# A change to a kernel

A Trainium2 kernel in Tile. Each change is traced through the code before it is run; then its result is given, and at the end why.

## The inputs

From the reference program:

~~~python
D_MODEL = 2048
BATCH = 1
SEQ = 256
DEPTH = 2
DEC_BATCH = 1
DEC_SEQ = 32
PAST_LEN = 256
CHUNK = 64
N_AB_LAYERS = (DEPTH + 1) // 2
N_ATT_LAYERS = DEPTH // 2
RMS_EPS = 1e-6
MIX_WIDTH = D_MODEL
H_RET = 4
DV_RET = MIX_WIDTH // 2 // H_RET
DK_RET = DV_RET
H_GLA = 4
DV_GLA = MIX_WIDTH // 2 // H_GLA
DK_GLA = DV_GLA // 2
GLA_GATE_RANK = 16
GLA_GATE_TAU = 16.0
ROPE_BASE = 10000.0
AB_SPLIT = (H_RET * DK_RET, H_RET * DK_RET, H_RET * DV_RET, H_RET * DV_RET,
            H_GLA * DK_GLA, H_GLA * DK_GLA, H_GLA * DV_GLA, H_GLA * DV_GLA, GLA_GATE_RANK)
AB_IN_WIDTH = 2 * H_RET * DK_RET + 2 * H_RET * DV_RET + 2 * H_GLA * DK_GLA + 2 * H_GLA * DV_GLA + GLA_GATE_RANK
H_ATT = 16
DH_ATT = MIX_WIDTH // H_ATT
LEFT_CHUNKS = 8
MAX_REL = 256
NEG_INF = -1e30
D_FF = 5632
CONV_W = 3
kernel_name = "hybrid_streaming_retention_gla_chunkattn_convffn_step"
~~~

The reference program's inputs, by name, type and shape:

~~~text
x_prompt: float32 [1, 256, 2048]
x_sample: float32 [1, 32, 2048]
state_ret: float32 [1, 1, 4, 256, 256]
state_gla: float32 [1, 1, 4, 128, 256]
cache_attn_k: float32 [1, 1, 256, 16, 128]
cache_attn_v: float32 [1, 1, 256, 16, 128]
state_ffn_conv: float32 [2, 1, 2, 5632]
norm_mix_g: float32 [2, 2048]
w_in_ab: float32 [1, 2048, 7184]
gla_gate_w2: float32 [1, 16, 512]
gla_gate_b: float32 [1, 512]
ret_norm_g: float32 [1, 256]
gla_norm_g: float32 [1, 256]
w_out_ab: float32 [1, 2048, 2048]
w_qkv_att: float32 [1, 2048, 6144]
rel_bias_att: float32 [1, 16, 513]
w_out_att: float32 [1, 2048, 2048]
norm_ffn_g: float32 [2, 2048]
w_ffn_up: float32 [2, 2048, 11264]
ffn_conv_w: float32 [2, 3, 5632]
ffn_conv_b: float32 [2, 5632]
w_ffn_down: float32 [2, 5632, 2048]
norm_final_g: float32 [2048]
~~~

## The kernel

This version passes the check below.

~~~python
import numpy as np
import concourse.bass as bass
from concourse import mybir
F32 = mybir.dt.float32
F32R = mybir.dt.float32r
U32 = mybir.dt.uint32
AF = mybir.ActivationFunctionType
ALU = mybir.AluOpType
PSUM = bass.MemoryType.PSUM
P = 128
D = 2048
KD = D // P
TP = 256
TS = 32
T = TP + TS
FF = 5632
NF = FF // P
HALF = NF // 2
EPS = 1e-6
H_RET = 4
H_GLA = 4
H_ATT = 16
RANK = 16
N_FIRST = 2
WCH = 8
LEVELS = (128, 64, 32, 16, 8, 4, 2)
RELW = 2 * 256 + 1 + TS
NEG = -1e30
GRP = P // TS
KEPT = 2 * GRP
QUARTER = [slice(i * TS, (i + 1) * TS) for i in range(GRP)]
QA, KA, VA, GA, QB, KB, VB, GB = 0, 8, 16, 24, 32, 36, 40, 48
class Trunk:
    def __init__(self, tc, a, ctx):
        self.tc, self.nc, self.a = tc, tc.nc, a
        pool = lambda name, bufs, **kw: ctx.enter_context(tc.tile_pool(name=name, bufs=bufs, **kw))
        self.cp = pool("const", 1)
        self.wp = pool("wts", 4)
        self.sp = pool("small", 2)
        self.acc_ps = pool("acc", 4, space=PSUM)
        self.mm_ps = pool("mm", 4, space=PSUM)
    def const(self, name, shape, dt=F32, src=None, eng=None):
        t = self.cp.tile(shape, dt, name=name, tag=name)
        if src is not None:
            (eng or self.nc.gpsimd).dma_start(t, src)
        return t
    def weights(self, src, n, lo=False):
        nc = self.nc
        w = self.wp.tile([P, WCH, P], F32, name="w", tag="w", bufs=4)[:, :n, :]
        h = self.wp.tile([P, WCH, P], F32R, name="wh", tag="wh", bufs=3)[:, :n, :]
        l = self.wp.tile([P, WCH, P], F32R, name="wl", tag="wl", bufs=3)[:, :n, :]
        nc.sync.dma_start(w, src)
        nc.scalar.copy(h, w)
        nc.vector.tensor_tensor(l, w, h.bitcast(F32), op=ALU.subtract)
        return h, l
    def project(self, src, xh, xl, nk, k0=0, chunks=None, part=None, ps=None):
        if ps is None:
            ps = self.acc_ps.tile([P, 512], F32, name="acc", tag="acc")[:, :T]
        chunks = chunks or range(0, nk, WCH)
        for c in chunks if part is None else chunks[part : part + 1]:
            n = min(WCH, nk - c)
            h, l = self.weights(src[:, k0 + c : k0 + c + n, :], n)
            for j in range(n):
                first, last = c == chunks[0] and j == 0, c == chunks[-1] and j == n - 1
                self.passes(ps, h[:, j, :], l[:, j, :], xh[c + j], xl[c + j], first, last)
        return ps
    def input_product(self, w):
        return self.project(w, self.xh, self.xl, KD)
    def passes(self, ps, h, l, xh, xl, first, last):
        nc = self.nc
        nc.tensor.matmul(ps, lhsT=h, rhs=xh, start=first, stop=False)
        nc.tensor.matmul(ps, lhsT=h, rhs=xl, start=False, stop=False)
        nc.tensor.matmul(ps, lhsT=l, rhs=xh, start=False, stop=last)
    def first_products(self, src, xw, lo_h):
        nc = self.nc
        ps = [self.acc_ps.tile([P, 512], F32, name="acc", tag="acc")[:, :T] for _ in range(N_FIRST + 1)]
        cuts = (0, 1, 2, 4, 6, 8, 10, 12, 14, 16)
        for _ in range(10):
            nc.tensor.matmul(self.mm()[:, :P], lhsT=self.ones, rhs=self.ones, start=True, stop=True)
        for c, (i, j) in enumerate(zip(cuts, cuts[1:])):
            n = j - i
            nc.sync.dma_start(xw[:, i:j, :], src[:, i:j, :])
            w = xw[:, i:j, T : T + N_FIRST * P].rearrange("p k (o m) -> p k o m", o=N_FIRST)
            wlo = xw[:, i:j, T + N_FIRST * P :]
            lo = lo_h[:, i:j, :]
            tile = lambda tag: self.wp.tile([P, WCH, P], F32R, name=tag, tag=tag, bufs=3)[
                :, : N_FIRST * n, :
            ].rearrange("p (k o) m -> p k o m", o=N_FIRST)
            h, l = tile("wh"), tile("wl")
            for k in range(i, j):
                self.gain_in(k, 0)
                if k == i:
                    if c:
                        nc.scalar.copy(h, w)
                    else:
                        nc.vector.tensor_copy(h, w)
                    nc.vector.tensor_tensor(l, w, h.bitcast(F32), op=ALU.subtract)
                    nc.gpsimd.tensor_copy(lo[:, :, :RANK], wlo)
                    nc.gpsimd.tensor_tensor(
                        lo[:, :, RANK : 2 * RANK], wlo, lo[:, :, :RANK].bitcast(F32), op=ALU.subtract
                    )
                first, last = k == 0, k == KD - 1
                at = k - i
                for o in range(N_FIRST):
                    nc.tensor.matmul(ps[o], lhsT=h[:, at, o, :], rhs=self.xh[k], start=first, stop=False)
                for o in range(N_FIRST):
                    nc.tensor.matmul(ps[o], lhsT=h[:, at, o, :], rhs=self.xl[k], start=False, stop=False)
                for o in range(N_FIRST):
                    nc.tensor.matmul(ps[o], lhsT=l[:, at, o, :], rhs=self.xh[k], start=False, stop=last)
                nc.tensor.matmul(ps[-1], lhsT=lo[:, at, :], rhs=self.xh[k], start=first, stop=False)
                nc.tensor.matmul(ps[-1], lhsT=lo[:, at, :], rhs=self.xl[k], start=False, stop=last)
            if j == 12:
                self.first_square(xw[:, :, :T], 0)
        return ps
    def first_squares(self, x):
        nc = self.nc
        for c in range(4, KD, 4):
            self.first_square(x, c)
            nc.vector.tensor_tensor(x[:, 0:4, :], x[:, 0:4, :], x[:, c : c + 4, :], op=ALU.add)
        nc.vector.tensor_tensor(x[:, 0:2, :], x[:, 0:2, :], x[:, 2:4, :], op=ALU.add)
        nc.vector.tensor_tensor(x[:, 0, :], x[:, 0, :], x[:, 1, :], op=ALU.add)
        self.ssq = x[:, 0, :]
    def first_square(self, x, c):
        self.nc.scalar.activation(x[:, c : c + 4, :], x[:, c : c + 4, :], AF.Square)
    def mm(self):
        return self.mm_ps.tile([P, 512], F32, name="mm", tag="mm")
    def split(self, h, l, v):
        self.nc.scalar.copy(h, v)
        self.nc.vector.tensor_tensor(l, v, h.bitcast(F32), op=ALU.subtract)
    def rsqrt(self, out, ms_ps, inv_n, p=P, n=T, tag="rs"):
        nc = self.nc
        v = self.sp.tile([p, n], F32, name="rv", tag=tag + "v", bufs=1)
        s = self.sp.tile([p, n], F32, name="rsq", tag=tag + "s", bufs=1)
        y = self.sp.tile([p, n], F32, name="ry", tag=tag + "y", bufs=1)
        nc.vector.tensor_scalar(v, ms_ps, inv_n, EPS, op0=ALU.mult, op1=ALU.add)
        nc.scalar.activation(s, v, AF.Sqrt)
        nc.vector.reciprocal(y, s)
        nc.vector.tensor_tensor(s, y, y, op=ALU.mult)
        nc.vector.scalar_tensor_tensor(s, s, -0.5, v, op0=ALU.mult, op1=ALU.mult)
        nc.vector.scalar_tensor_tensor(out, s, 1.5, y, op0=ALU.add, op1=ALU.mult)
    def norm_in(self, k, n):
        self.gain_in(k, n)
        self.square_in(k)
    def gain_in(self, k, n):
        nc = self.nc
        g = self.gains[:, n, k : k + 1]
        nc.scalar.activation(self.xh[k], self.x[k], AF.Copy, scale=g)
        nc.vector.scalar_tensor_tensor(
            self.xl[k], self.x[k], g, self.xh[k].bitcast(F32), op0=ALU.mult, op1=ALU.subtract
        )
    def square_in(self, k, apart=False):
        nc = self.nc
        if apart:
            self.sq_last = self.sp.tile([P, T], F32, name="sql", tag="sq", bufs=2)
            nc.scalar.activation(self.sq_last, self.x[k], AF.Square)
        elif k == 0:
            self.ssq = self.sp.tile([P, T], F32, name="ssq", tag="ssq", bufs=2)
            nc.scalar.activation(self.ssq, self.x[k], AF.Square)
        else:
            sq = self.sp.tile([P, T], F32, name="sq", tag="sq", bufs=2)
            nc.scalar.activation(sq, self.x[k], AF.Square)
            nc.vector.tensor_tensor(self.ssq, self.ssq, sq, op=ALU.add)
    def norm_stat(self):
        self.nc.scalar.copy(self.R, self.norm_spread(self.norm_sums()))
    def norm_sums(self):
        nc = self.nc
        m = T // 3
        ps = self.mm()
        parts = [self.ssq] + ([self.sq_last] if self.sq_last is not None else [])
        for t in range(3):
            for i, x in enumerate(parts):
                nc.tensor.matmul(
                    ps[:m, t : t + 1], lhsT=x[:, t * m : (t + 1) * m], rhs=self.ones[:, :1],
                    start=i == 0, stop=i == len(parts) - 1,
                )
        r = self.sp.tile([m, 3], F32, name="rn", tag="rn", bufs=1)
        self.rsqrt(r, ps[:m, :3], 1.0 / D, m, 3, "rn")
        d = self.sp.tile([m, 3, m], F32, name="rd", tag="rd", bufs=1)
        nc.vector.tensor_tensor(
            d,
            self.ident[:m, None, :m].to_broadcast([m, 3, m]),
            r[:, :, None].to_broadcast([m, 3, m]),
            op=ALU.mult,
        )
        return d
    def norm_spread(self, d):
        nc = self.nc
        m = T // 3
        ps = self.mm()[:, :T]
        for t in range(3):
            nc.tensor.matmul(
                ps[:, t * m : (t + 1) * m], lhsT=self.ones[:m, :], rhs=d[:, t, :], start=True, stop=True
            )
        return ps
    def run(self, ctx):
        nc, a = self.nc, self.a
        self.xh = [self.const(f"xh{k}", [P, T], F32R) for k in range(KD)]
        self.xl = [self.const(f"xl{k}", [P, T], F32R) for k in range(KD)]
        self.bh_all = self.const("bh", [P, KD, T], F32R)
        self.bl_all = self.const("bl", [P, KD, T], F32R)
        self.bh = [self.bh_all[:, k, :] for k in range(KD)]
        self.bl = [self.bl_all[:, k, :] for k in range(KD)]
        self.R = self.const("R", [P, T])
        self.ones = self.const("ones", [P, P])
        nc.vector.memset(self.ones, 1.0)
        self.gains = self.const("gains", [P, 5, KD], F32, a["gains"], nc.scalar)
        self.sq_last = None
        with self.tc.tile_pool(name="in", bufs=1) as pool:
            sums = self.start(pool)
        with self.tc.tile_pool(name="ab", bufs=1) as pool:
            self.ab_mixer(pool, *sums)
        with self.tc.tile_pool(name="x", bufs=1) as xp:
            x = xp.tile([P, KD * T + 24], F32, name="x", tag="x")[:, : KD * T].rearrange("p (k t) -> p k t", t=T)
            self.x = [x[:, k, :] for k in range(KD)]
            for k in range(0, KD, 4):
                nc.sync.dma_start(x[:, k : k + 4, :], a["xT"][:, k : k + 4, :])
            self.out_proj(a["w_out_ab"], 1, (WCH, 0))
            with self.tc.tile_pool(name="f0", bufs=2) as pool:
                self.ffn(pool, 0, 2, x)
            with self.tc.tile_pool(name="c", bufs=2) as pool:
                self.chain(
                    self.att_heads(pool), 3,
                    lambda: self.out_start(a["w_out_att"], (0, WCH), 2),
                )
            self.out_proj(a["w_out_att"], 3, (0, WCH))
            with self.tc.tile_pool(name="f1", bufs=2) as pool:
                self.ffn(pool, 1, 4, x)
    def chain(self, heads, front, tail):
        for _ in range(front):
            next(heads[0])
        for h, n in zip(heads, heads[1:] + [None]):
            for i in range(front):
                if n is not None:
                    next(n)
                elif i == 0:
                    tail()
                next(h, None)
    def out_start(self, w, chunks, n):
        self.started = [self.project(w[m], self.bh, self.bl, KD, chunks=chunks, part=0) for m in range(n)]
    def start(self, pool):
        nc, a = self.nc, self.a
        w = a["w_in"]
        nc.scalar.activation(self.R[:, :1], self.ones[:, :1], AF.Sqrt)
        xw = self._one(pool, "xw", [P, KD, T + N_FIRST * P + RANK])
        x_in = xw[:, :, :T]
        self.x = [x_in[:, k, :] for k in range(KD)]
        lo_h = self._one(pool, "lo_h", [P, KD, P], None, F32R)
        nc.gpsimd.memset(lo_h.bitcast(F32)[:, :, 2 * RANK :], 0.0)
        k0, q0, lo_ps = self.first_products(a["x_first"], xw, lo_h)
        self.ident = self.const("ident", [P, P], F32, a["ident"], nc.sync)
        v0 = self.input_product(w[VB])
        self.first_squares(x_in)
        d = self.norm_sums()
        v1 = self.mm()[:, :T]
        second = lambda part: self.project(w[VB + 1], self.xh, self.xl, KD, chunks=(0, WCH), part=part, ps=v1)
        second(0)
        nc.scalar.copy(self.R, self.norm_spread(d))
        return k0, q0, v0, lo_ps, second
    def out_proj(self, w, n, chunks):
        for m in range(KD):
            if m < len(self.started):
                ps = self.project(w[m], self.bh, self.bl, KD, chunks=chunks, part=1, ps=self.started[m])
            else:
                ps = self.project(w[m], self.bh, self.bl, KD, chunks=chunks)
            self.nc.vector.tensor_tensor(self.x[m], self.x[m], ps, op=ALU.add)
            self.norm_in(m, n)
        self.norm_stat()
    def ffn(self, pool, layer, n, x_all):
        nc, a = self.nc, self.a
        bh = self.bh + [self._one(pool, f"bh{k}", [P, T], None, F32R) for k in range(KD, HALF)]
        bl = self.bl + [self._one(pool, f"bl{k}", [P, T], None, F32R) for k in range(KD, HALF)]
        convp = self._one(pool, "convp", [P, NF, 4], a["convp"][:, layer])
        hist = self._one(pool, "hist", [P, NF, 2], a["hist"][:, layer])
        conv_out = self._one(pool, "conv_out", [P, NF, 4])
        gps = [self._one(pool, f"gp{i}", [P, T + 4]) for i in range(3)]
        for gp in gps:
            nc.gpsimd.memset(gp[:, 0:2], 0.0)
        up, down = a["w_ffn_up"][layer], a["w_ffn_down"][layer]
        last = layer == 1
        for half in range(2):
            for fl in range(HALF):
                f = half * HALF + fl
                g = self.input_product(up[f])
                u = self.input_product(up[NF + f])
                gp = gps[f % 3]
                nc.gpsimd.tensor_copy(gp[:, TP + 2 : TP + 4], hist[:, f, :])
                nc.vector.tensor_tensor(gp[:, 2 : TP + 2], g[:, :TP], self.R[:, :TP], op=ALU.mult)
                nc.vector.tensor_tensor(gp[:, TP + 4 :], g[:, TP:], self.R[:, TP:], op=ALU.mult)
                nc.gpsimd.tensor_copy(conv_out[:, f, 0:2], gp[:, TP : TP + 2])
                nc.gpsimd.tensor_copy(conv_out[:, f, 2:4], gp[:, T + 2 : T + 4])
                cw = convp[:, f, :]
                W = T + 2
                gc = pool.tile([P, W], F32, name="gc", tag="gc")
                nc.vector.tensor_scalar(gc, gp[:, 0:W], cw[:, 0:1], cw[:, 3:4], op0=ALU.mult, op1=ALU.add)
                for w in (1, 2):
                    nc.vector.scalar_tensor_tensor(
                        gc, gp[:, w : w + W], cw[:, w : w + 1], gc, op0=ALU.mult, op1=ALU.add
                    )
                s = pool.tile([P, W], F32, name="sg", tag="sg")
                nc.scalar.activation(s, gc, AF.Silu)
                v = pool.tile([P, T], F32, name="v", tag="v")
                nc.vector.tensor_tensor(v, u, self.R, op=ALU.mult)
                nc.vector.tensor_tensor(v[:, :TP], v[:, :TP], s[:, :TP], op=ALU.mult)
                nc.vector.tensor_tensor(v[:, TP:], v[:, TP:], s[:, TP + 2 :], op=ALU.mult)
                self.split(bh[fl], bl[fl], v)
            if last and half == 1:
                nc.scalar.activation(self.R[:, :1], self.R[:, :1], AF.Sqrt)
            if half == 1:
                nc.gpsimd.dma_start(a["conv_out"][:, layer], conv_out)
            for m in range(KD):
                ps = self.project(down[m], bh, bl, HALF, half * HALF)
                nc.vector.tensor_tensor(self.x[m], self.x[m], ps, op=ALU.add)
                if half == 1:
                    if last:
                        self.square_in(m, m == KD - 1)
                        nc.scalar.activation(self.x[m], self.x[m], AF.Copy, scale=self.gains[:, n, m : m + 1])
                    else:
                        self.norm_in(m, n)
        if not last:
            self.norm_stat()
            return
        R = self.norm_spread(self.norm_sums())
        y = pool.tile([P, KD, T], F32, name="y", tag="y", bufs=1)
        cuts = (0, 1, 4, 8, 12, 16)
        for i, j in zip(cuts, cuts[1:]):
            nc.vector.tensor_tensor(
                y[:, i:j, :], x_all[:, i:j, :], R[:, None, :].to_broadcast([P, j - i, T]), op=ALU.mult
            )
            nc.sync.dma_start(a["yT"][:, i:j, :], y[:, i:j, :])
    def parted(self, pool, ps, name, sample, scale=None, bufs=None):
        nc = self.nc
        z = pool.tile([P, TP], F32, name=name, tag=name, bufs=bufs)
        for out, c in ((z, slice(0, TP)), (sample, slice(TP, T))):
            if scale is None:
                nc.vector.tensor_tensor(out, ps[:, c], self.R[:, c], op=ALU.mult)
            else:
                nc.vector.scalar_tensor_tensor(out, ps[:, c], scale, self.R[:, c], op0=ALU.mult, op1=ALU.mult)
        return z
    def gate(self, pool, w, i, sample):
        return self.parted(pool, self.input_product(w), f"gz{i}", sample, bufs=1)
    def head_out(self, pool, o, gates, hd, g):
        nc = self.nc
        sq = pool.tile([P, TP], F32, name="hsq", tag="hsq", bufs=1)
        sq2 = pool.tile([P, TP], F32, name="hsq2", tag="hsq2", bufs=1)
        nc.scalar.activation(sq, o[0], AF.Square)
        nc.scalar.activation(sq2, o[1], AF.Square)
        nc.vector.tensor_tensor(sq, sq, sq2, op=ALU.add)
        ps = self.mm()[:, :TP]
        nc.tensor.matmul(ps, lhsT=self.ones, rhs=sq, start=True, stop=True)
        rstd = pool.tile([P, TP], F32, name="hr", tag="hr", bufs=2)
        self.rsqrt(rstd, ps, 1.0 / 256, P, TP)
        for i in range(2):
            z = gates[i]
            nc.scalar.activation(z, z, AF.Silu)
            on = pool.tile([P, TP], F32, name="on", tag="on", bufs=2)
            nc.vector.scalar_tensor_tensor(on, o[i], g[:, i : i + 1], rstd, op0=ALU.mult, op1=ALU.mult)
            nc.vector.tensor_tensor(on, on, z, op=ALU.mult)
            self.split(self.bh[2 * hd + i][:, :TP], self.bl[2 * hd + i][:, :TP], on)
    def to_tokens(self, pool, feats, name, width, scale=None, bufs=1):
        nc = self.nc
        out = pool.tile([P, 2, width], F32, name=name, tag=name, bufs=bufs)
        for t in range(2):
            ps = self.mm()
            for i, f in enumerate(feats):
                nc.tensor.transpose(ps[:, i * P : (i + 1) * P], f[:, t * P : (t + 1) * P], self.ident)
            if scale is None:
                nc.scalar.copy(out[:, t, :], ps[:, :width])
            else:
                nc.vector.tensor_scalar(out[:, t, :], ps[:, :width], scale[:, t : t + 1], None, op0=ALU.mult)
        return out
    def sample_tokens(self, pool, x, n, name, scale=None):
        nc = self.nc
        ps = self.mm()[:, : n * P]
        for i in range(n):
            nc.tensor.transpose(ps[:, i * P : (i + 1) * P], x[:, i * P : (i + 1) * P], self.ident)
        out = pool.tile([P, n * P], F32, name=name, tag=name, bufs=1)
        if scale is None:
            nc.scalar.copy(out, ps)
        else:
            nc.vector.tensor_scalar(out, ps, scale, None, op0=ALU.mult)
        return out
    def sample_sum(self, pool, own, vt, qs, st):
        nc = self.nc
        po = self.mm()[:, :256]
        nc.tensor.matmul(po, lhsT=own, rhs=vt, start=True, stop=False, skip_group_check=True)
        n = qs.shape[1]
        for j in range(n):
            for c, s in zip(QUARTER, st):
                nc.tensor.matmul(
                    po[c], lhsT=qs[:, j, c], rhs=s[:, j * 256 : (j + 1) * 256], start=False, stop=j == n - 1, skip_group_check=True
                )
        o = pool.tile([P, 256], F32, name="os", tag="os", bufs=1)
        ms = pool.tile([P, 1], F32, name="oms", tag="oms", bufs=1)
        nc.scalar.activation(o, po, AF.Square, accum_out=ms)
        self.rsqrt(ms, ms, 1.0 / 256, P, 1, "rt")
        nc.vector.tensor_scalar(o, po, ms, None, op0=ALU.mult)
        return o
    def sample_out(self, pool, o, z, g, first):
        nc = self.nc
        ps = self.mm()[:, :256]
        for i in range(2):
            nc.tensor.transpose(ps[:, i * P : (i + 1) * P], o[:, i * P : (i + 1) * P], self.ident)
        z = z.rearrange("p i h t -> p i (h t)")
        nc.scalar.activation(z, z, AF.Silu)
        for i in range(2):
            on = pool.tile([P, P], F32, name="ons", tag="ons", bufs=2)
            nc.vector.scalar_tensor_tensor(
                on, ps[:, i * P : (i + 1) * P], g[:, i : i + 1], z[:, i, :], op0=ALU.mult, op1=ALU.mult
            )
            heads = slice(first + i, first + 2 * GRP, 2)
            self.split(
                self.bh_all[:, heads, TP:], self.bl_all[:, heads, TP:], on.rearrange("p (h t) -> p h t", h=GRP)
            )
    def reversed(self, ps, prompt, sample):
        nc = self.nc
        nc.vector.tensor_tensor(prompt[:, ::-1], ps[:, :TP], self.R[:, :TP], op=ALU.mult)
        nc.vector.tensor_tensor(sample[:, ::-1], ps[:, TP:], self.R[:, TP:], op=ALU.mult)
    def scaled(self, pool, ps, name, scale=None, bufs=None):
        nc = self.nc
        z = pool.tile([P, T], F32, name=name, tag=name, bufs=bufs)
        if scale is None:
            nc.vector.tensor_tensor(z, ps, self.R, op=ALU.mult)
        else:
            nc.vector.scalar_tensor_tensor(z, ps, scale, self.R, op0=ALU.mult, op1=ALU.mult)
        return z
    def ab_mixer(self, pool, k0, q0, v0, lo_ps, second):
        nc, a = self.nc, self.a
        w = a["w_in"]
        one = lambda name, shape, src=None, dt=F32: self._one(pool, name, shape, src, dt)
        sums = one("sums", [P, H_GLA, T])
        keep = pool.tile([P, T], F32, name="keep", tag="rx", bufs=2)
        nc.gpsimd.memset(keep, 1.0)
        for t in (0, P, TP):
            nc.gpsimd.memset(keep[:, t : t + 1], 0.0)
        masks = one("masks", [P, 7, 64], a["masks"], U32)
        eyem = self.ident.bitcast(U32)
        w2 = pool.tile([P, 512], F32, name="w2", tag="rst", bufs=GRP)[: 2 * RANK + 1]
        nc.gpsimd.dma_start(w2, a["w2"])
        lo = pool.tile([P, T], F32, name="lo", tag="rx", bufs=2)[: 2 * RANK + 1]
        nc.vector.memset(lo, 1.0)
        nc.vector.tensor_tensor(lo[: 2 * RANK], lo_ps[: 2 * RANK], self.R[: 2 * RANK], op=ALU.mult)
        hg = one("hg", [P, 2, 2], a["hg"])
        def gates():
            for h in range(H_GLA):
                ps = self.mm()[:, :T]
                nc.tensor.matmul(ps, lhsT=w2[:, h * P : (h + 1) * P], rhs=lo, start=True, stop=True)
                x = pool.tile([P, T], F32, name="sp", tag="rx", bufs=2)
                nc.scalar.activation(x, ps, AF.Softplus, scale=-1.0)
                nc.vector.tensor_tensor_scan(sums[:, h, :], keep, x, 0.0, op0=ALU.mult, op1=ALU.subtract)
        bd = one("bd", [P, GRP], a["bd"])
        four = lambda name, n: one(name, [P, n, GRP, TS])
        g4 = {x: four(f"g{x}4", n) for x, n in (("k", 1), ("q", 1), ("v", 2), ("z", 2))}
        r4 = {x: four(f"r{x}4", 2) for x in "kqvz"}
        gst, rst = [], []
        gla_sample = self.gla_sample(pool, g4, gst, sums, bd, hg[:, 1, :])
        ret_sample = self.ret_sample(pool, r4, rst, hg[:, 0, :])
        late = {}
        def ret(hd):
            if hd == 0:
                late["cos"], late["sin"] = one("cosR", [P, T], a["cos"]), one("sinR", [P, T], a["sin"])
                for t in late.values():
                    nc.gpsimd.tensor_tensor(t, t, self.R, op=ALU.mult)
                late["kdec"] = one("kdec", [P, H_RET, 2], a["kdec"])
            aside = {0: gla_sample, H_RET - 1: ret_sample}.get(hd, iter(()))
            yield from self.ret_head(pool, hd, w, late["cos"], late["sin"], late["kdec"], hg, r4, rst, aside)
        heads = [
            self.gla_head(pool, hd, w, sums, masks, eyem, hg, g4, gst, (k0, q0, v0, gates, second) if hd == 0 else None)
            for hd in range(H_GLA)
        ] + [ret(hd) for hd in range(H_RET)]
        self.chain(heads, 2, lambda: self.out_start(a["w_out_ab"], (WCH, 0), 3))
    def _one(self, pool, name, shape, src=None, dt=F32):
        t = pool.tile(shape, dt, name=name, tag=name, bufs=1)
        if src is not None:
            self.nc.gpsimd.dma_start(t, src)
        return t
    def gla_head(self, pool, hd, w, sums, masks, eyem, hg, s4, sts, first):
        nc, a = self.nc, self.a
        k = first[0] if first else self.input_product(w[KB + hd])
        k = self.parted(pool, k, "k0", s4["k"][:, 0, hd, :])
        q = first[1] if first else self.input_product(w[QB + hd])
        q = self.parted(pool, q, "q0", s4["q"][:, 0, hd, :], P**-0.5)
        yield
        v = first[2] if first else self.input_product(w[VB + 2 * hd])
        v = [self.parted(pool, v, "v0", s4["v"][:, 0, hd, :])]
        if first:
            first[3]()
        v1 = first[4](1) if first else self.input_product(w[VB + 2 * hd + 1])
        v.append(self.parted(pool, v1, "v1", s4["v"][:, 1, hd, :]))
        gate = lambda i: self.gate(pool, w[GB + 2 * hd + i], i, s4["z"][:, i, hd, :])
        z = [gate(0)] if first else []
        st = pool.tile([P, 256], F32, name="gst", tag="gst", bufs=GRP)
        nc.gpsimd.dma_start(st, a["state_gla"][hd])
        sts.append(st)
        E = pool.tile([P, 9, TP], F32, name="E", tag="E", bufs=1)
        b = sums[:, hd, :TP]
        for i, l in enumerate(LEVELS):
            self.to_middle(E[:, i, :], b, l)
            if i == 1:
                self.decay(E[:, 0:2, :], E[:, 0:2, :])
        self.decay(E[:, 2:7, :], E[:, 2:7, :])
        self.decay(E[:, 7, P:], b[:, P:])
        for out, n, end in ((E[:, 7, :P], 0, P), (E[:, 8, P:], P, TP)):
            nc.vector.tensor_tensor(out, b[:, end - 1 : end].to_broadcast([P, P]), b[:, n:end], op=ALU.subtract)
            self.decay(out, out)
        z.append(gate(len(z)))
        vt = self.to_tokens(pool, v, "vt", 256, bufs=2)
        pT = [pool.tile([P, TP - t * P], F32, name=f"pT{t}", tag=f"pT{t}") for t in range(2)]
        for x in pT:
            nc.gpsimd.memset(x[:, :P], 0.0)
        sc = [self.mm(), self.mm()]
        for i, l in enumerate(LEVELS):
            qk = pool.tile([P, TP], F32, name="qk", tag="qk", bufs=3)
            self.decayed(qk, k, q, E[:, i, :], l)
            for t in range(2):
                x = qk[:, t * P : (t + 1) * P]
                rhs = _halves(x, l)[:, :, 1, :]
                nc.tensor.matmul(sc[t][:, i * 64 : (i + 1) * 64], lhsT=x, rhs=rhs, start=True, stop=True)
        for t in range(2):
            for i, l in enumerate(LEVELS):
                self.merge(pT[t][:, :P], masks[:, i, :], sc[t][:, i * 64 : (i + 1) * 64], l)
        qk = pool.tile([P, TP], F32, name="qk", tag="qk", bufs=3)
        nc.vector.tensor_tensor(qk[:, :P], k[:, :P], E[:, 7, :P], op=ALU.mult)
        nc.vector.tensor_tensor(qk[:, P:], q[:, P:], E[:, 7, P:], op=ALU.mult)
        ps = self.mm()[:, : 3 * P]
        nc.tensor.matmul(ps[:, :P], lhsT=qk[:, :P], rhs=qk[:, P:], start=True, stop=True)
        for t in range(2):
            c = slice(t * P, (t + 1) * P)
            nc.tensor.matmul(ps[:, P + t * P : 2 * P + t * P], lhsT=k[:, c], rhs=q[:, c], start=True, stop=True)
        nc.scalar.copy(pT[0][:, P:], ps[:, :P])
        for t in range(2):
            nc.vector.copy_predicated(pT[t][:, :P], eyem, ps[:, P + t * P : 2 * P + t * P])
        if not first:
            z.append(gate(1))
        o = self.prompt_sum(pool, vt, (pT[0], pT[1][:, :P]))
        kf = pool.tile([P, TP], F32, name="kf", tag="kf", bufs=1)
        nc.vector.tensor_scalar(kf[:, :P], qk[:, :P], E[:, 7, TP - 1 : TP], None, op0=ALU.mult)
        nc.vector.tensor_tensor(kf[:, P:], k[:, P:], E[:, 8, P:], op=ALU.mult)
        kft = self.to_tokens(pool, [kf], "kt", P)
        ps = self.mm()[:, :256]
        for t in range(2):
            nc.tensor.matmul(ps, lhsT=kft[:, t, :], rhs=vt[:, t, :], start=t == 0, stop=t == 1)
        so = pool.tile([P, 256], F32, name="so", tag="so", bufs=1)
        nc.scalar.copy(so, ps)
        nc.gpsimd.dma_start(a["gla_out"][hd, :, 0, :], so)
        yield
        self.head_out(pool, o, z, 4 + hd, hg[:, 1, :])
    def to_middle(self, out, b, l):
        n = b.shape[-1]
        x, e = _halves(b, l), _halves(out, l)
        mid = x[:, :, 0, l // 2 - 1 : l // 2].to_broadcast([P, n // l, l // 2])
        self.nc.vector.tensor_tensor(e[:, :, 0, :], mid, x[:, :, 0, :], op=ALU.subtract)
        self.nc.vector.tensor_tensor(e[:, :, 1, :], x[:, :, 1, :], mid, op=ALU.subtract)
    def decay(self, out, x):
        self.nc.scalar.activation(out, x, AF.Exp, scale=1.0 / 16.0)
    def decayed(self, out, k, q, e, l):
        for s, src in ((0, k), (1, q)):
            self.nc.vector.tensor_tensor(
                _halves(out, l)[:, :, s, :], _halves(src, l)[:, :, s, :], _halves(e, l)[:, :, s, :], op=ALU.mult
            )
    def merge(self, out, mask, scores, l):
        blocks = lambda x: x.rearrange("p (b h) -> p b h", h=l // 2)
        self.nc.vector.copy_predicated(_halves(out, l)[:, :, 1, :], blocks(mask), blocks(scores))
    def prompt_sum(self, pool, vt, pT):
        nc = self.nc
        o = []
        for i in range(2):
            c = slice(i * P, (i + 1) * P)
            po = self.mm()[:, :TP]
            nc.tensor.matmul(po, lhsT=vt[:, 0, c], rhs=pT[0], start=True, stop=False)
            nc.tensor.matmul(po[:, P:], lhsT=vt[:, 1, c], rhs=pT[1], start=False, stop=True)
            ob = pool.tile([P, TP], F32, name=f"o{i}", tag=f"o{i}", bufs=2)
            nc.scalar.copy(ob, po)
            o.append(ob)
        return o
    def gla_sample(self, pool, s4, st, sums, bd, g):
        nc, a = self.nc, self.a
        masks = self._one(pool, "masks4", [P, 5 * 16 + TS], a["masks4"], U32)
        k, q = [s4[x].rearrange("p o h t -> p (o h t)") for x in "kq"]
        levels = LEVELS[2:]
        E = pool.tile([P, 9 * TP], F32, name="E", tag="E", bufs=1).rearrange("p (l t) -> p l t", t=P)
        b, qk, kf, qs = E[:, 7, :], E[:, 8:13, :], E[:, 13, :], E[:, 14:15, :]
        each = lambda x: x.rearrange("p (h t) -> p h t", h=GRP)
        nc.vector.tensor_copy(each(b), sums[:, :, TP:])
        for i, l in enumerate(levels):
            self.to_middle(E[:, i, :], b, l)
        nc.vector.tensor_tensor(
            each(E[:, 6, :]), each(b)[:, :, TS - 1 :].to_broadcast([P, GRP, TS]), each(b), op=ALU.subtract
        )
        self.decay(E[:, 0:5, :], E[:, 0:5, :])
        self.decay(E[:, 5, :], b)
        self.decay(E[:, 6, :], E[:, 6, :])
        yield
        for i, l in enumerate(levels):
            self.decayed(qk[:, i, :], k, q, E[:, i, :], l)
        nc.vector.tensor_tensor(qs[:, 0, :], q, E[:, 5, :], op=ALU.mult)
        nc.vector.tensor_tensor(kf, k, E[:, 6, :], op=ALU.mult)
        yield
        sc = self.mm()[:, : 5 * 16 + TS]
        for i, l in enumerate(levels):
            for c in QUARTER:
                x = qk[:, i, c]
                nc.tensor.matmul(
                    sc[c, i * 16 : (i + 1) * 16], lhsT=x, rhs=_halves(x, l)[:, :, 1, :], start=True, stop=True
                )
        for c in QUARTER:
            nc.tensor.matmul(sc[c, 5 * 16 :], lhsT=k[:, c], rhs=q[:, c], start=True, stop=True)
        vt = self.sample_tokens(pool, s4["v"].rearrange("p i h t -> p (i h t)"), 2, "vt4")
        kt = self.sample_tokens(pool, kf, 1, "kt4")
        pS = pool.tile([P, TS], F32, name="pS4", tag="pS4", bufs=1)
        nc.gpsimd.memset(pS, 0.0)
        for i, l in enumerate(levels):
            at = slice(i * 16, (i + 1) * 16)
            self.merge(pS, masks[:, at], sc[:, at], l)
        nc.vector.copy_predicated(pS, masks[:, 5 * 16 :], sc[:, 5 * 16 :])
        own = pool.tile([P, GRP, TS], F32, name="own4", tag="own4", bufs=1)
        nc.vector.tensor_tensor(
            own,
            pS[:, None, :].to_broadcast([P, GRP, TS]),
            bd[:, :, None].to_broadcast([P, GRP, TS]),
            op=ALU.mult,
        )
        yield
        o = self.sample_sum(pool, own.rearrange("p h t -> p (h t)"), vt, qs, st)
        ps = [self.mm()[:, :256] for _ in range(GRP)]
        for h, c in enumerate(QUARTER):
            nc.tensor.matmul(ps[h], lhsT=kt[c, :], rhs=vt[c, :], start=True, stop=True)
        for h in range(GRP):
            last = E[:, 5, (h + 1) * TS - 1 : (h + 1) * TS]
            nc.vector.scalar_tensor_tensor(st[h], st[h], last, ps[h], op0=ALU.mult, op1=ALU.add)
            nc.gpsimd.dma_start(a["gla_out"][h, :, 1, :], st[h])
        yield
        self.sample_out(pool, o, s4["z"], g, 2 * H_RET)
    def ret_head(self, pool, hd, w, cosR, sinR, kdec, hg, s4, sts, aside):
        nc, a = self.nc, self.a
        dec = pool.tile([P, 384], F32, name="dec", tag="dec")
        nc.gpsimd.dma_start(dec, a["dec"][hd])
        st = pool.tile([P, 2, 256], F32, name="rst", tag="rst", bufs=GRP)
        nc.gpsimd.dma_start(st, a["state_ret"][hd])
        sts.append(st.rearrange("p j v -> p (j v)"))
        def rope(base, name):
            z = [self.input_product(w[base + 2 * hd + i]) for i in range(2)]
            out = [pool.tile([P, TP], F32, name=f"{name}{i}", tag=f"{name}{i}") for i in range(2)]
            for i, op in ((0, ALU.subtract), (1, ALU.add)):
                x, y = [pool.tile([P, T], F32, name="rx", tag="rx", bufs=2) for _ in range(2)]
                nc.vector.tensor_tensor(x, z[i], cosR, op=ALU.mult)
                nc.vector.tensor_tensor(y, z[1 - i], sinR, op=ALU.mult)
                nc.vector.tensor_tensor(out[i], x[:, :TP], y[:, :TP], op=op)
                nc.vector.tensor_tensor(s4[name][:, i, hd, :], x[:, TP:], y[:, TP:], op=op)
            return out
        k = rope(KA, "k")
        if hd == 0:
            next(aside, None)
        q = rope(QA, "q")
        if hd == 0:
            next(aside, None)
        yield
        v = [
            self.parted(pool, self.input_product(w[VA + 2 * hd + i]), f"v{i}", s4["v"][:, i, hd, :])
            for i in range(2)
        ]
        kt = self.to_tokens(pool, k, "kt", 256, kdec[:, hd, :])
        ps = self.mm()[:, : 3 * P]
        for i in range(2):
            nc.tensor.matmul(ps[:, :TP], lhsT=k[i][:, :P], rhs=q[i], start=i == 0, stop=i == 1)
        for i in range(2):
            nc.tensor.matmul(ps[:, TP:], lhsT=k[i][:, P:], rhs=q[i][:, P:], start=i == 0, stop=i == 1)
        pT = pool.tile([P, 3 * P], F32, name="pT0", tag="pT0")
        nc.vector.tensor_tensor(pT, ps, dec, op=ALU.mult)
        next(aside, None)
        gate = lambda i: self.gate(pool, w[GA + 2 * hd + i], i, s4["z"][:, i, hd, :])
        z = [gate(0)]
        vt = self.to_tokens(pool, v, "vt", 256, bufs=2)
        next(aside, None)
        z.append(gate(1))
        o = self.prompt_sum(pool, vt, (pT[:, :TP], pT[:, TP:]))
        next(aside, None)
        so = pool.tile([P, 2, 256], F32, name="so", tag="so", bufs=1)
        for i in range(2):
            c = slice(i * P, (i + 1) * P)
            ps = self.mm()[:, :256]
            for t in range(2):
                nc.tensor.matmul(ps, lhsT=kt[:, t, c], rhs=vt[:, t, :], start=t == 0, stop=t == 1)
            nc.scalar.copy(so[:, i, :], ps)
        nc.gpsimd.dma_start(a["ret_out"][hd, :, 0], so)
        yield
        self.head_out(pool, o, z, hd, hg[:, 0, :])
        next(aside, None)
    def ret_sample(self, pool, s4, st, g):
        nc, a = self.nc, self.a
        qdec = self._one(pool, "qdec", [P, P], a["qdec"])
        dec = self._one(pool, "dec4", [P, P], a["dec4"])
        kdec = self._one(pool, "kdec4", [P, 1], a["kdec4"])
        k, q, v = [s4[x].rearrange("p i h t -> p i (h t)") for x in "kqv"]
        qs = pool.tile([P, 2, P], F32, name="qs4", tag="qsr", bufs=1)
        nc.vector.tensor_tensor(qs, q, qdec[:, None, :].to_broadcast([P, 2, P]), op=ALU.mult)
        sc = self.mm()[:, :TS]
        for j in range(2):
            for c in QUARTER:
                nc.tensor.matmul(
                    sc[c], lhsT=k[:, j, c], rhs=q[:, j, c], start=j == 0, stop=j == 1, skip_group_check=True
                )
        own = pool.tile([P, GRP, TS], F32, name="own4", tag="own4", bufs=1)
        nc.vector.tensor_tensor(
            own, sc[:, None, :].to_broadcast([P, GRP, TS]), dec.rearrange("p (h t) -> p h t", h=GRP), op=ALU.mult
        )
        flat = lambda x: x.rearrange("p i n -> p (i n)")
        kt = self.sample_tokens(pool, flat(k), 2, "ktr", kdec)
        vt = self.sample_tokens(pool, flat(v), 2, "vt4")
        yield
        o = self.sample_sum(pool, own.rearrange("p h t -> p (h t)"), vt, qs, st)
        yield
        ps = [self.mm() for _ in range(GRP)]
        for j in range(2):
            for h, c in enumerate(QUARTER):
                nc.tensor.matmul(
                    ps[h][:, j * 256 : (j + 1) * 256], lhsT=kt[c, j * P : (j + 1) * P], rhs=vt[c, :],
                    start=True, stop=True,
                )
        for h in range(GRP):
            decay = float(np.float32(np.exp(TS * np.log1p(-(2.0 ** (-5.0 - h))))))
            nc.vector.scalar_tensor_tensor(st[h], st[h], decay, ps[h], op0=ALU.mult, op1=ALU.add)
            nc.gpsimd.dma_start(a["ret_out"][h, :, 1], st[h].rearrange("p (j v) -> p j v", j=2))
        yield
        self.sample_out(pool, o, s4["z"], g, 0)
    def att_heads(self, pool):
        bd = self._one(pool, "bd", [P, GRP], self.a["bd"])
        heads = []
        for g in range(H_ATT // GRP):
            v4 = []
            kept = []
            for i in range(GRP):
                last = self.att_sample(pool, g, kept, v4, bd) if i == GRP - 1 else iter(())
                heads.append(self.att_head(pool, g * GRP + i, kept, v4, last))
        return heads
    def att_head(self, pool, hd, kept, v4, sample):
        nc, a = self.nc, self.a
        w = a["w_qkv"]
        scale = P**-0.5
        X = mybir.AxisListType.X
        k = pool.tile([P, T + TP], F32, name="ak", tag="ak", bufs=KEPT)
        vc = pool.tile([P, 2, P], F32, name="vc", tag="vc", bufs=KEPT)
        nc.gpsimd.dma_start(k[:, T:], a["cache_k"][hd])
        nc.gpsimd.dma_start(vc, a["cache_v"][hd])
        bias = pool.tile([P, TP], F32, name="bias", tag="bias")
        rel = a["rel"]
        nc.gpsimd.dma_start(bias, bass.AP(rel.tensor, rel.offset + hd * RELW + 256 - 127, [[1, P], [1, TP]]))
        nc.gpsimd.memset(bias[:64, :64], NEG)
        q = self.scaled(pool, self.input_product(w[hd]), "aq", scale, bufs=KEPT)
        self.reversed(self.input_product(w[16 + hd]), k[:, :TP], k[:, TP:T])
        nc.gpsimd.dma_start(a["k_out"][hd], k[:, :T])
        kept.append((q, k, vc))
        yield
        if not v4:
            v4.append(pool.tile([P, GRP, TS], F32, name="av4", tag="av4"))
        v = pool.tile([P, TP], F32, name="av", tag="av")
        self.reversed(self.input_product(w[32 + hd]), v, v4[0][:, hd % GRP, :])
        nc.gpsimd.dma_start(a["v_out"][hd], v)
        yield
        ps = self.mm()
        nc.tensor.matmul(ps[:, :P], lhsT=q[:, :P], rhs=k[:, P:TP], start=True, stop=True)
        nc.tensor.matmul(ps[:, P:384], lhsT=q[:, P:TP], rhs=k[:, :TP], start=True, stop=True)
        vt = pool.tile([P, 2, P], F32, name="avt", tag="avt")
        pv = self.mm()
        nc.tensor.transpose(pv[:, :P], v[:, :P], self.ident)
        nc.tensor.transpose(pv[:, P:TP], v[:, P:], self.ident)
        nc.scalar.copy(vt, pv[:, :TP].rearrange("p (t d) -> p t d", t=2))
        s = pool.tile([P, 384], F32, name="as", tag="as")
        mx = pool.tile([P, 2], F32, name="mx", tag="mx")
        sm = pool.tile([P, 2], F32, name="sm", tag="sm")
        nc.vector.tensor_tensor(s[:, :P], ps[:, :P], bias[:, :P], op=ALU.add)
        nc.vector.tensor_tensor(s[:, P:], ps[:, P:384], bias, op=ALU.add)
        parts = ((s[:, :P], 0), (s[:, P:], 1))
        for x, i in parts:
            nc.vector.tensor_reduce(mx[:, i : i + 1], x, axis=X, op=ALU.max, negate=True)
        for x, i in parts:
            nc.scalar.activation(x, x, AF.Exp, bias=mx[:, i : i + 1], accum_out=sm[:, i : i + 1])
        nc.vector.reciprocal(sm, sm)
        for x, i in parts:
            nc.vector.tensor_scalar(x, x, sm[:, i : i + 1], None, op0=ALU.mult)
        next(sample, None)
        yield
        p0 = pool.tile([P, TP], F32, name="ap0", tag="ap0")
        p1 = pool.tile([P, P], F32, name="ap1", tag="ap1")
        ps = self.mm()
        nc.tensor.transpose(ps[:, :P], s[:, :P], self.ident)
        nc.tensor.transpose(ps[:, P:TP], s[:, TP:384], self.ident)
        nc.tensor.transpose(ps[:, TP:384], s[:, P:TP], self.ident)
        nc.scalar.copy(p0, ps[:, :TP])
        nc.scalar.copy(p1, ps[:, TP:384])
        next(sample, None)
        yield
        po = self.mm()[:, :TP]
        nc.tensor.matmul(po, lhsT=vt[:, 1, :], rhs=p0, start=True, stop=False)
        nc.tensor.matmul(po[:, P:], lhsT=vt[:, 0, :], rhs=p1, start=False, stop=True)
        self.split(self.bh[hd][:, :TP], self.bl[hd][:, :TP], po)
        next(sample, None)
        yield
        next(sample, None)
    def att_sample(self, pool, g, kept, v4, bd):
        nc, a = self.nc, self.a
        quarter = [slice(i * TS, (i + 1) * TS) for i in range(GRP)]
        bias = pool.tile([P, T], F32, name="bias_s", tag="bias_s")
        rel = a["rel"]
        at = rel.offset + g * GRP * RELW + 256 - 31
        nc.gpsimd.dma_start(bias, bass.AP(rel.tensor, at, [[RELW, GRP], [1, TS], [1, T]]))
        nc.gpsimd.dma_start(a["v_out_s"][g], v4[0])
        ps = self.mm()[:, :T]
        for c, (q, k, _) in zip(quarter, kept):
            nc.tensor.matmul(ps[c], lhsT=q[:, TP:], rhs=k[:, TP:], start=True, stop=True)
        pv = self.mm()[:, :P]
        nc.tensor.transpose(pv, v4[0].rearrange("p h t -> p (h t)"), self.ident)
        vt = pool.tile([P, P], F32, name="avt4", tag="avt4")
        nc.scalar.copy(vt, pv)
        s = pool.tile([P, T], F32, name="as4", tag="as4")
        own = pool.tile([P, GRP, TS], F32, name="own4", tag="own4")
        mx = pool.tile([P, 1], F32, name="mx4", tag="mx4")
        sm = pool.tile([P, 1], F32, name="sm4", tag="sm4")
        nc.vector.tensor_tensor(s, ps, bias, op=ALU.add)
        nc.vector.tensor_reduce(mx, s, axis=mybir.AxisListType.X, op=ALU.max, negate=True)
        nc.scalar.activation(s, s, AF.Exp, bias=mx, accum_out=sm)
        nc.vector.tensor_tensor(
            own,
            s[:, None, :TS].to_broadcast([P, GRP, TS]),
            bd[:, :, None].to_broadcast([P, GRP, TS]),
            op=ALU.mult,
        )
        nc.vector.reciprocal(sm, sm)
        yield
        ps = self.mm()
        nc.tensor.transpose(ps[:, :P], own.rearrange("p h t -> p (h t)"), self.ident)
        for i in range(2):
            nc.tensor.transpose(ps[:, (i + 1) * P : (i + 2) * P], s[:, TS + i * P : TS + (i + 1) * P], self.ident)
        pT = pool.tile([P, 3, P], F32, name="ap4", tag="ap4")
        nc.scalar.copy(pT, ps[:, :384].rearrange("p (t q) -> p t q", t=3))
        yield
        po = self.mm()[:, :P]
        nc.tensor.matmul(po, lhsT=pT[:, 0, :], rhs=vt, start=True, stop=False, skip_group_check=True)
        for i in range(2):
            for c, (_, _, vc) in zip(quarter, kept):
                nc.tensor.matmul(
                    po[c], lhsT=pT[:, 1 + i, c], rhs=vc[:, i, :], start=False, stop=i == 1, skip_group_check=True
                )
        o = pool.tile([P, P], F32, name="ao4", tag="ao4")
        nc.vector.tensor_scalar(o, po, sm, None, op0=ALU.mult)
        yield
        ps = self.mm()[:, :P]
        nc.tensor.transpose(ps, o, self.ident)
        heads = slice(g * GRP, (g + 1) * GRP)
        self.split(
            self.bh_all[:, heads, TP:], self.bl_all[:, heads, TP:], ps.rearrange("p (h t) -> p h t", h=GRP)
        )
def _halves(x, l):
    return x.rearrange("p (b two h) -> p b two h", two=2, h=l // 2)
def _tiles(w):
    k, m = w.shape
    return np.ascontiguousarray(w.reshape(k // P, P, m // P, P).transpose(2, 1, 0, 3))
def _cols(v):
    v = v.reshape(*v.shape[:-1], v.shape[-1] // P, P)
    return np.moveaxis(v, -1, 0)
def _constants():
    f32 = np.float32
    half = 128
    inv = (10000.0 ** (-(np.arange(half, dtype=f32) / f32(half)).astype(np.float64))).astype(f32)
    pos = np.arange(T, dtype=f32)
    ang = (inv[:, None] * pos[None, :]).astype(f32).astype(np.float64)
    c = {"cos": np.cos(ang).astype(f32), "sin": np.sin(ang).astype(f32)}
    c["ident"] = np.eye(P, dtype=f32)
    c["bd"] = np.repeat(np.eye(GRP, dtype=f32), TS, axis=0)
    s, t = np.arange(P)[:, None], np.arange(P)[None, :]
    masks = np.zeros((P, 7, 64), np.uint32)
    for i, l in enumerate(LEVELS):
        mid = t // l * l + l // 2
        behind = t >= mid
        m = (s // l == t // l) & (s < mid) & behind
        masks[:, i] = m[:, behind[0]]
    c["masks"] = masks
    small = [masks[:TS, 2 + i, : TS // 2] for i in range(5)] + [np.eye(TS, dtype=np.uint32)]
    c["masks4"] = np.tile(np.concatenate(small, axis=1), (GRP, 1))
    lg = np.log1p(-(2.0 ** (-5.0 - np.arange(H_RET))))
    dec = np.zeros((H_RET, P, 384))
    dec4 = np.zeros((GRP, TS, GRP, TS))
    kdec = np.zeros((P, H_RET, 2))
    kdec4 = np.zeros((GRP, TS))
    qdec = np.zeros((P, H_RET, TS))
    decays = lambda diff, h: np.where(diff >= 0, np.exp(np.maximum(diff, 0) * lg[h]), 0.0) / 16
    j, ts = np.arange(P)[:, None], np.arange(TS)
    for h in range(H_RET):
        dec[h, :, :TP] = decays(np.arange(TP)[None, :] - j, h)
        dec[h, :, TP:] = decays(np.arange(P)[None, :] - j, h)
        dec4[h, :, h, :] = decays(ts[None, :] - ts[:, None], h)
        kdec[:, h, 0] = np.exp((TP - 1 - np.arange(P)) * lg[h]) / 16
        kdec[:, h, 1] = np.exp((P - 1 - np.arange(P)) * lg[h]) / 16
        kdec4[h] = np.exp((TS - 1 - ts) * lg[h]) / 16
        qdec[:, h, :] = np.exp((ts + 1.0) * lg[h])
    c["dec"], c["kdec"] = dec.astype(f32), kdec.astype(f32)
    c["dec4"], c["kdec4"] = dec4.reshape(P, P).astype(f32), kdec4.reshape(P, 1).astype(f32)
    c["qdec"] = qdec.reshape(P, P).astype(f32)
    return c
_OUTS = {
    "yT": (P, KD, T),
    "ret_out": (H_RET, P, 2, 2, 256),
    "gla_out": (H_GLA, P, 2, 256),
    "k_out": (H_ATT, P, T),
    "v_out": (H_ATT, P, TP),
    "v_out_s": (H_ATT // GRP, P, GRP, TS),
    "conv_out": (P, 2, NF, 4),
}
def kernel(**inputs):
    from contextlib import ExitStack
    import concourse.bacc as bacc
    import concourse.tile as tile
    from concourse.bass_utils import run_bass_kernel_spmd
    x = {k: np.asarray(v) for k, v in inputs.items()}
    arr = dict(_constants())
    xt = np.concatenate([x["x_prompt"][0], x["x_sample"][0]], axis=0)
    arr["xT"] = xt.T.reshape(KD, P, T).transpose(1, 0, 2)
    g = np.stack(
        [x["norm_mix_g"][0], x["norm_ffn_g"][0], x["norm_mix_g"][1], x["norm_ffn_g"][1], x["norm_final_g"]]
    )
    arr["gains"] = _cols(g)
    arr["w_in"] = _tiles(x["w_in_ab"][0][:, : 56 * P])
    w_lo = x["w_in_ab"][0][:, 56 * P :].reshape(KD, P, RANK).transpose(1, 0, 2)
    arr["x_first"] = np.concatenate([arr["xT"], arr["w_in"][KB], arr["w_in"][QB], w_lo], axis=2)
    arr["w_out_ab"] = _tiles(x["w_out_ab"][0])
    arr["w_qkv"] = _tiles(x["w_qkv_att"][0])
    arr["w_out_att"] = _tiles(x["w_out_att"][0])
    arr["w_ffn_up"] = np.stack([_tiles(w) for w in x["w_ffn_up"]])
    arr["w_ffn_down"] = np.stack([_tiles(w) for w in x["w_ffn_down"]])
    arr["w2"] = np.concatenate([x["gla_gate_w2"][0], x["gla_gate_w2"][0], x["gla_gate_b"]], axis=0)
    arr["hg"] = _cols(np.concatenate([x["ret_norm_g"], x["gla_norm_g"]], axis=0))
    cp = np.concatenate([x["ffn_conv_w"], x["ffn_conv_b"][:, None]], axis=1)
    arr["convp"] = _cols(cp).transpose(0, 1, 3, 2)
    arr["hist"] = _cols(x["state_ffn_conv"][:, 0]).transpose(0, 1, 3, 2)
    arr["state_ret"] = x["state_ret"][0, 0].reshape(H_RET, 2, P, 256).transpose(0, 2, 1, 3)
    arr["state_gla"] = x["state_gla"][0, 0]
    arr["cache_k"] = x["cache_attn_k"][0, 0, ::-1].transpose(1, 2, 0)
    arr["cache_v"] = x["cache_attn_v"][0, 0, ::-1].reshape(2, P, H_ATT, P).transpose(2, 1, 0, 3)
    rel = x["rel_bias_att"][0]
    arr["rel"] = np.concatenate([rel, np.repeat(rel[:, -1:], TS, axis=1)], axis=1)
    arr = {k: np.ascontiguousarray(v) for k, v in arr.items()}
    nc = bacc.Bacc("TRN2", target_bir_lowering=False, num_devices=1)
    aps = {
        k: nc.dram_tensor(f"in_{k}", v.shape, mybir.dt.from_np(v.dtype), kind="ExternalInput").ap()
        for k, v in arr.items()
    }
    for k, s in _OUTS.items():
        aps[k] = nc.dram_tensor(f"out_{k}", s, F32, kind="ExternalOutput").ap()
    with tile.TileContext(nc) as tc, ExitStack() as ctx:
        Trunk(tc, aps, ctx).run(ctx)
    r = run_bass_kernel_spmd(nc, [{f"in_{k}": v for k, v in arr.items()}], core_ids=[0])
    o = {k: np.asarray(r.results[0][f"out_{k}"]) for k in _OUTS}
    y = o["yT"].transpose(2, 1, 0).reshape(T, D)
    ret = o["ret_out"].transpose(2, 0, 3, 1, 4).reshape(2, 1, 1, H_RET, 256, 256)
    gla = o["gla_out"].transpose(2, 0, 1, 3).reshape(2, 1, 1, H_GLA, P, 256)
    kk = o["k_out"].transpose(2, 0, 1)[None, None]
    kp, ks = kk[:, :, :TP][:, :, ::-1], kk[:, :, TP:][:, :, ::-1]
    vp = o["v_out"][:, :, ::-1].transpose(2, 0, 1)[None, None]
    vs = o["v_out_s"][..., ::-1].transpose(3, 0, 2, 1).reshape(1, 1, TS, H_ATT, P)
    cv = o["conv_out"].reshape(P, 2, NF, 2, 2).transpose(3, 1, 4, 2, 0).reshape(2, 2, 1, 2, FF)
    out = (
        y[None, :TP], y[None, TP:], ret[0], gla[0], kp, vp, cv[0],
        ret[1], gla[1], ks, vs, cv[1],
    )
    return tuple(np.ascontiguousarray(z) for z in out)
~~~

## The check

Each version is built for the chip and then run in the instruction-level simulator with its race detector on. The run must end, and the outputs must be finite and agree with the reference within bounds. A version can fail by a data race, a semaphore race, a deadlock, NaN or inf, wrong values, a read of memory that it has not written, or a refusal by the build. The simulator fills memory that was never written with NaN and refuses most reads of bytes that still belong to an earlier tile. Tile gives a tile its slot at its first write; tiles of one tag take their slots in the order in which the code first writes them, while other ready work may be reordered; a deadlock over slots is found when the kernel is built.

## Change 1, to the kernel above

~~~diff
--- before.py
+++ after.py
@@ -440,8 +440,8 @@
         nc.vector.memset(lo, 1.0)
         nc.vector.tensor_tensor(lo[: 2 * RANK], lo_ps[: 2 * RANK], self.R[: 2 * RANK], op=ALU.mult)
         hg = one("hg", [P, 2, 2], a["hg"])
-        def gates():
-            for h in range(H_GLA):
+        def gates(heads):
+            for h in heads:
                 ps = self.mm()[:, :T]
                 nc.tensor.matmul(ps, lhsT=w2[:, h * P : (h + 1) * P], rhs=lo, start=True, stop=True)
                 x = pool.tile([P, T], F32, name="sp", tag="rx", bufs=2)
@@ -483,7 +483,7 @@
         v = first[2] if first else self.input_product(w[VB + 2 * hd])
         v = [self.parted(pool, v, "v0", s4["v"][:, 0, hd, :])]
         if first:
-            first[3]()
+            first[3]([0])
         v1 = first[4](1) if first else self.input_product(w[VB + 2 * hd + 1])
         v.append(self.parted(pool, v1, "v1", s4["v"][:, 1, hd, :]))
         gate = lambda i: self.gate(pool, w[GB + 2 * hd + i], i, s4["z"][:, i, hd, :])
@@ -529,7 +529,9 @@
         nc.scalar.copy(pT[0][:, P:], ps[:, :P])
         for t in range(2):
             nc.vector.copy_predicated(pT[t][:, :P], eyem, ps[:, P + t * P : 2 * P + t * P])
-        if not first:
+        if first:
+            first[3](range(1, H_GLA))
+        else:
             z.append(gate(1))
         o = self.prompt_sum(pool, vt, (pT[0], pT[1][:, :P]))
         kf = pool.tile([P, TP], F32, name="kf", tag="kf", bufs=1)
~~~

### Trace

1. Hunks in order.
 - `gates()` becomes `gates(heads)`. Per head it touches one `mm` PSUM tile, one `sp` tile (tag `rx`, `bufs=2`) and `sums[:, h, :]`.
 - `first[3]()` becomes `first[3]([0])`, so only head 0's sums are made there.
 - After the `copy_predicated` pair, `first[3](range(1, H_GLA))` is added for head 0, and `z.append(gate(1))` moves to the `else`. The late call reads `w2`, `lo`, `keep`.

2. Are the arguments and gate counts right? `first` is `(k0, q0, v0, gates, second)`, so `first[3]` is `gates`. `[0]` plus `range(1, 4)` covers heads 0, 1, 2, 3 once each. For head 0, `z = [gate(0)]` and then `z.append(gate(len(z)))` gives gate 1. For the other heads `z` starts empty, gets gate 0, then gate 1 in the `else`. Two gates either way, as before.

3. Are `sums[:, 1..3, :]` written before they are read? `chain` with `front=2` calls `next(heads[0])` twice. The first runs to the yield after `q`, the second to the yield after `gla_out`, and the latter contains both `gates` calls. Head 1's read `b = sums[:, hd, :TP]` is in its own second segment, traced later. `gla_sample` reads `sums[:, :, TP:]` only when advanced in retention head 0. Program order gives written data for every reader.

4. Who holds the `rx` slots? In pool `ab`: `keep` (tag `rx`, `bufs=2`), first written by `nc.gpsimd.memset(keep, 1.0)`, and `lo` (tag `rx`, `bufs=2`), first written by `nc.vector.memset(lo, 1.0)`. Both slots are taken. The third tile of the tag is `sp` of head 0, first written by `nc.scalar.activation(x, ps, AF.Softplus, scale=-1.0)`. It needs `keep` or `lo` released.

5. How did that work before? `keep` is read by all four scans, and scan 0 itself reads `sp` 0, so `keep` cannot go first. `lo` is read only by the four matmuls `lhsT=w2[...], rhs=lo`. Those need `mm` slots, not `sp`. Tag `mm` has 4 slots. `v1` from `start` holds one, which leaves three for ps0, ps1, ps2. `v1` is finished by `second(1)` and its `parted`, which need weights, `xh`, `R` and no sums, so that ready work can free the slot for ps3. Then `lo` ends, `sp` 0 takes its slot, and `sp` 1 to 3 follow as each scan finishes. The old arrangement therefore rested on all matmuls on `lo` being able to run ahead of the first Softplus.

6. Can they still? After the change the readers of `lo` are matmul 0 (early) and matmuls 1, 2, 3 (late). `lo` is released only after matmul 3. The `mm` tiles between, in code order: `v1` is earlier, ps0, two in `to_tokens(pool, v, "vt", ...)`, the two of `sc = [self.mm(), self.mm()]`, then `ps = self.mm()[:, : 3 * P]`, then the late ps1, ps2, ps3. Tiles of one tag are first written in code order, so ps1 cannot be first written before `sc[0]`, `sc[1]` and the 3P tile are.

7. What does `sc[0]` need? Its first write is `matmul(sc[t][:, ...], lhsT=x, rhs=rhs)` with `x` from `qk`. `self.decayed(qk, k, q, E[:, i, :], l)` reads `E[:, 0, :]`, which `to_middle` makes from `b = sums[:, 0, :TP]`. That is written by scan 0, which reads `sp` 0, which waits for a slot of `rx`.

8. Closing the ring: `sp` 0 waits for the release of `lo`. The release waits for the late matmuls on heads 1 to 3. Their `mm` tiles come after `sc`. `sc` waits for `E`, `E` for `sums[:, 0]`, and that for `sp` 0. Could `keep` open the ring? No: scans 0 to 3 all read it, scan 0 among them. Could another `rx` tile help? The only others are in `rope`, later still.

9. Could reordering lift a late matmul ahead? The operands `w2` and `lo` are ready, but the slot order of tag `mm` stops it. In plain code order it is blocked as well, since Softplus 0 stands ahead of it. No schedule escapes.

10. Remaining places: operands and shapes of the gate instructions are unchanged, and the late matmul writes `[P, 288]` fp32, inside a 2 KiB bank. Nothing else is new in memory. `w2` sits in tag `rst` with `bufs=GRP`; its release merely moves later, still before `ret_head` asks for the fourth `rst` tile.

11. Weighing: dataflow and indices are correct, so values would be right if it ran. The circular wait between the two-slot `rx` tag and the ordered `mm` tag holds on every schedule and is met at build time, before any simulated instruction. The forecast is a deadlock over slots.

Verdict before the run: it deadlocks (chance of passing: 4 in 100).

### Result

The version deadlocked.

~~~text
DeadlockException: Deadlock detected!
Tile pT0_1211 (needed by I-1213, InstMemset from kernel.py::509) is waiting for a slot of tag 'pT0' (without tag= or offset=, a tile's tag is its name) of pool 'ab' (bufs=1); all of that tag's slots are held by pT0_723.
Tile pT1_1212 (needed by I-1214, InstMemset from kernel.py::509) is waiting for a slot of tag 'pT1' (without tag= or offset=, a tile's tag is its name) of pool 'ab' (bufs=1); all of that tag's slots are held by pT1_724.
Tile sp_526 (needed by I-527, InstActivation from kernel.py::448) is waiting for a slot of tag 'rx' of pool 'ab' (bufs=2); all of that tag's slots are held by keep_491, lo_500.
Tile dec_3175 (needed by I-3176, InstDMACopy from kernel.py::638) is waiting for a slot of tag 'dec' (without tag= or offset=, a tile's tag is its name) of pool 'ab' (bufs=1); all of that tag's slots are held by dec_2448.
Tile rst_4389 (needed by I-4390, InstDMACopy from kernel.py::640) is waiting for a slot of tag 'rst' (without tag= or offset=, a tile's tag is its name) of pool 'ab' (bufs=4); all of that tag's slots are held by rst_2450, rst_3177, rst_3783, w2_498.
Tile k0_890 (needed by I-891, InstTensorTensor from kernel.py::335) is waiting for a slot of tag 'k0' (without tag= or offset=, a tile's tag is its name) of pool 'ab' (bufs=1); all of that tag's slots are held by k0_515.
Tile q0_954 (needed by I-955, InstTensorScalarPtr from kernel.py::337) is waiting for a slot of tag 'q0' (without tag= or offset=, a tile's tag is its name) of pool 'ab' (bufs=1); all of that tag's slots are held by q0_518.
Tile gz0_1199 (needed by I-1200, InstTensorTensor from kernel.py::335) is waiting for a slot of tag 'gz0' (without tag= or offset=, a tile's tag is its name) of pool 'ab' (bufs=1); all of that tag's slots are held by gz0_623.
[cut]
~~~

## Trying a fix

Step 8 found this ring: `sp_526` waits for tag `rx` (`bufs=2`), held by `keep_491` and `lo_500`. A repair can keep `lo` off those slots. Tag `dec` suits: 384 columns hold its 288, and its next tile comes only in `ret_head`.

~~~diff
--- before.py
+++ after.py
@@ -437,5 +437,5 @@
         w2 = pool.tile([P, 512], F32, name="w2", tag="rst", bufs=GRP)[: 2 * RANK + 1]
         nc.gpsimd.dma_start(w2, a["w2"])
-        lo = pool.tile([P, T], F32, name="lo", tag="rx", bufs=2)[: 2 * RANK + 1]
+        lo = pool.tile([P, T], F32, name="lo", tag="dec")[: 2 * RANK + 1]
         nc.vector.memset(lo, 1.0)
         nc.vector.tensor_tensor(lo[: 2 * RANK], lo_ps[: 2 * RANK], self.R[: 2 * RANK], op=ALU.mult)
~~~

With `lo` in tag `dec`, `sp` of head 0 takes the second `rx` slot at once, and each scan frees it for the next head. The late matmuls no longer gate that slot. The slot size of `dec` stays 1536 bytes, so the pool does not grow. The new risk is that the first `dec` table waits for `lo`, whose last matmul comes much earlier in code order. A second hidden slot fault seems unlikely. Chance of passing: 93 in 100.

The patched version passed the check.

The run confirms that moving `lo` to tag `dec` cures the fault and that no second slot fault stood behind it; the patched version was not run on a chip. It keeps the whole split of `gates`. It adds one wait: the first `dec` table cannot be loaded before the last matmul on `lo`. The code shows no other place to mend. The run does not print slot sizes, so 1536 bytes rests on the code.

## Why change 1 failed

The deciding rule is the check's stated one: tiles of one tag are first written in the order of the code, however ready their operands are. It puts the late `ps` tiles behind `sc`, and so the end of `lo` behind the very scan that needs the slot of `lo`.

Before the change all four matmuls on `lo` stood together with no `sc` tile between them, so `lo` could be released before the first Softplus.

On a chip. The build stops while the instructions are being ordered, so no program exists and nothing reaches a chip.

The trace in hindsight. Steps 4 to 8 decided it, and the ring they draw is the one that the message supports. Step 8 has one false phrase: "The only others are in `rope`, later still." The tag also holds three more `sp` tiles, for heads 1 to 3, which stand before `rope`; they come after the blocked first one, so the ring is unaffected. The result settles the holders of tag `rx`. The `mm` order link is not among the printed waits and rests on the stated rule and the code; the pass of the patched version, which leaves that order as it was and frees only the `rx` slot, agrees with it. The other printed waits are likely followers of the same stall, since they went with it.

To carry over. When a loop of producers is split so that some run later, list every reader of each tile that shares a small tag with their outputs, and check that at least one slot of that tag can come free without the very output that needs it. Count both waits on data and waits through another tag's first-write order. One such slot is enough: `keep` holds its slot through all four scans in the patched version too, and that version passes.
